# A change to a kernel

A Trainium2 kernel in raw Bass. Each change is traced through the code before it is run; then its result is given, and at the end why.

## The inputs

From the reference program:

~~~python
D_MODEL = 1024
BATCH = 1
SEQ = 512
DEPTH = 2
HEAD_DIM = 64
ROPE_THETA = 10000.0
Q_BLOCK = 128
A_HEADS = 8
A_KV_HEADS = 2
A_WINDOW = 128
B_HEADS = 4
IDX_HEADS = 4
IDX_DIM = 64
IDX_TOPK_MAX = 256
IDX_W_SCALE = (IDX_HEADS * IDX_DIM) ** -0.5
C_HEADS = 4
C_NOPE = 64
C_ROPE = 32
C_V = 64
C_Q_RANK = 256
C_KV_RANK = 128
A_Q = A_HEADS * HEAD_DIM
A_KV = A_KV_HEADS * HEAD_DIM
B_Q = B_HEADS * HEAD_DIM
B_KV = HEAD_DIM
IDX_Q = IDX_HEADS * IDX_DIM
IN_SPLITS = (A_Q, A_KV, A_KV, B_Q, B_KV, B_KV, IDX_Q, IDX_DIM, IDX_HEADS, C_Q_RANK, C_KV_RANK, C_ROPE)
IN_COLS = A_Q + 2 * A_KV + B_Q + 2 * B_KV + IDX_Q + IDX_DIM + IDX_HEADS + C_Q_RANK + C_KV_RANK + C_ROPE
MIX_WIDTH = A_HEADS * HEAD_DIM + B_HEADS * HEAD_DIM + C_HEADS * C_V
N_EXPERTS = 16
N_GROUPS = 4
EXPERTS_PER_GROUP = N_EXPERTS // N_GROUPS
TOP_K = 2
D_EXPERT = 256
DEEPNORM_ALPHA = (2 * DEPTH) ** 0.25
DEEPNORM_BETA = (8 * DEPTH) ** -0.25
LN_EPS = 1e-5
RMS_EPS = 1e-6
N_A_LAYERS = DEPTH // 2
def setup_inputs(seed=0):
    out = dict(first_inputs(seed))
    for name, value in second_inputs(seed + 1).items():
        if name != "x":
            out[name + "_2"] = value
    return out
def setup_inputs(seed=0):
    import zlib
    import numpy as np
    out = dict(_drawn_inputs(seed))
    spreads = {}
    factors = {'attn_sinks': 6.903, 'c_q_norm_g': 8.0, 'c_kv_norm_g': 8.0}
    for name, (base, spread) in spreads.items():
        noise = np.random.default_rng([zlib.crc32(name.encode()), seed]).standard_normal(out[name].shape)
        drawn = base * np.exp(spread * noise) if base else spread * noise
        out[name] = __import__('jax').numpy.asarray(drawn.astype(out[name].dtype))
    for name, factor in factors.items():
        out[name] = (out[name] * factor).astype(out[name].dtype)
    return out
~~~

## The kernel

This version passes the check below. Parts that the changes do not touch are left out, as marked.

~~~python
from contextlib import ExitStack
import numpy as np
import concourse.bass as bass
from concourse import mybir
F32, F32R, I32 = mybir.dt.float32, mybir.dt.float32r, mybir.dt.int32
ALU = mybir.AluOpType
ACT = mybir.ActivationFunctionType
AX = mybir.AxisListType
P, T, D, L = 128, 512, 1024, 2
KD = D // P
NT = T // P
HD = 64
# ... lines 13 to 15 left out
E, TOKG = 16, 4
RING = 2
SLOT = 12 * P + 32
GK = 11
MASKED = -1.0e30
CAUSAL = -1.0e38
TAKEN = -3.0e38
J_ROPE, N_ROPE, J_UP, J_OUT, N_JOBS = 6, 11, 17, 18, 18 + 8
A_ROPE, A_UP, A_OUT, A_ROUTER, A_MOE, N_ACC = 6, 17, 25, 33, 34, 42
UNITS = 64
UNITS_D = 64 * 1
NTILES = 7
SLOTS = NTILES * P
STEPS = 4 * NTILES
M_SLOT, M_UNITS = 1024, 6
C_IOTA, C_UPPER, C_ONES, C_COL = 0, SLOTS, SLOTS + P, SLOTS + 2 * P
C_THR, C_BASE, C_STEP, C_TILE = C_COL + NTILES, C_COL + NTILES + 3, C_COL + NTILES + 7, C_COL + NTILES + 11
# ... lines 33 to 36 left out
def build_program(nc, a, out):
    keys_dram = [nc.dram_tensor(f"keys_scratch_{n}", (P, KD * T), F32R, kind="Internal").ap() for n in ("hi", "lo")]
    with ExitStack() as ctx:
        cursor = [(nc.sbuf_base + 63) // 64 * 64]
        def sb(name, shape, dt=F32):
            size = int(np.prod(shape[1:])) * 4
            t = nc.alloc_sbuf_tensor_at(name, shape, dt, offset=cursor[0])
            cursor[0] += (size + 31) // 32 * 32
            assert cursor[0] <= nc.sbuf_usable_end, name
            return t
        def flat(t):
            return t[:, :, :].rearrange("p k t -> p (k t)")
        def one(ap, i):
            return ap[bass.ds(i, 1)].rearrange("a p n -> (a p) n")
# ... lines 51 to 55 left out
        at_stage = cursor[0]
# ... lines 57 to 69 left out
        ident, ones = sb("ident", [P, P]), sb("ones", [P, 1])
# ... lines 71 to 75 left out
        tabs, tabc = sb("rope_tab", [P, 2, T]), sb("rope_tab_c", [P, T])
        mask_a, mask_c = sb("mask_a", [P, 2 * P]), sb("mask_c", [P, T])
        tri = sb("ties", [P, 16])
# ... lines 79 to 100 left out
        hs_hi, hs_lo = sb("h_hi", [P, GK, T], F32R), sb("h_lo", [P, GK, T], F32R)
        cursor[0] = region1
        xg_hi, xg_lo = sb("x_slots_hi", [P, NTILES, D], F32R), sb("x_slots_lo", [P, NTILES, D], F32R)
        region_s = cursor[0]
# ... lines 105 to 111 stand in the diff
        g_hi, g_lo = sb("gates_hi", [P, NT * E], F32R), sb("gates_lo", [P, NT * E], F32R)
# ... lines 113 to 119 stand in the diff
               [over(at_xs_lo, f"moe_lo{i}", [P, M_SLOT], F32R, 4096 * (i - 3)) for i in range(3, 6)]
        xt_hi, xt_lo = over(at_xs_hi, "x_rows_hi", [P, NT, D], F32R), over(at_xs_lo, "x_rows_lo", [P, NT, D], F32R)
        ht_hi, ht_lo = over(at_xs_hi, "h_turned_hi", [P, 2, 256], F32R, 12288), over(at_xs_lo, "h_turned_lo", [P, 2, 256], F32R, 12288)
        gt2 = over(at_sums, "gates_by_slot", [E, SLOTS])
        gates_t = over(at_rstd, "logits", [E, T])
        slot_row = over(at_rstd, "slot_row", [P, T])
        h_slot, sg_slot = over(at_tmp, "h_slot", [P, 2, 256]), over(at_rot, "silu_slot", [P, 2, 256])
# ... lines 127 to 141 left out
        ps = ctx.enter_context(nc.psum_tensor("ps", [P, 8, T], F32))
        STAT, RB, MB = 2, 3, 4
        sem = lambda name: ctx.enter_context(nc.semaphore(name))
        const_landed, layer_landed, late_landed = sem("const_landed"), sem("layer_landed"), sem("late_landed")
        mask_landed = sem("mask_landed")
        w_landed = [sem(f"w_landed{s}") for s in range(RING)]
        w_hi_done = sem("w_hi_done")
        w_split = sem("w_split")
        acc_full = sem("acc_full")
        acc_free = [sem(f"acc_free{b}") for b in range(RING)]
# ... lines 152 to 162 left out
        ix_full, ix_relu, ix_used = sem("ix_full"), sem("ix_relu"), sem("ix_used")
        s_full, masked, p_exp, p_norm = sem("s_full"), sem("masked"), sem("p_exp"), sem("p_norm")
        pt_full, pt_copied = sem("pt_full"), sem("pt_copied")
# ... lines 166 to 173 stand in the diff
        g_hi_done, g_split = sem("gates_hi_done"), sem("gates_split")
        gt_full, gt_copied, gs_full = sem("gates_t_full"), sem("gates_t_copied"), sem("gates_slot_full")
        row_full, row_copied, selt_ready = sem("slot_row_full"), sem("slot_row_copied"), sem("sel_t_ready")
        gu_hi, gu_lo, gu_used = sem("gate_up_hi"), sem("gate_up_lo"), sem("gate_up_used")
        dn_hi, dn_lo, dn_lo_pool, dn_used = sem("down_hi"), sem("down_lo"), sem("down_lo_pool"), sem("down_used")
        silu_done, h_done = sem("silu_done"), sem("h_done")
# ... lines 180 to 189 left out
        JL, AL = N_JOBS // 2, N_ACC // 2
# ... lines 191 to 203 left out
        def units():
            for t in range(4):
                for h in range(2):
                    for qt in range(NT):
                        r, k0 = slice(64 * h, 64 * h + 64), max(qt - 1, 0)
                        yield dict(q=heads[r, t, qt * P:qt * P + P], keys=[(heads[r, 4, k0 * P:qt * P + P], 0)],
                                   W=(qt - k0 + 1) * P, mask=mask_a[:, (0 if qt else P):2 * P], scale=0.125,
                                   sink=4 * h + t, v=[va[:, b, 64 * h:64 * h + 64] for b in range(k0, qt + 1)],
                                   row=64 * h, tile=t, at=qt * P)
            for h in range(4):
                for qt in range(NT):
                    yield dict(q=qc[0:96, h, qt * P:qt * P + P], keys=[(kc[0:96, h, 0:qt * P + P], 0)],
                               W=(qt + 1) * P, mask=mask_c[:, (3 - qt) * P:T], scale=96 ** -0.5, sink=None,
                               v=[vc[:, b, 64 * h:64 * h + 64] for b in range(qt + 1)],
                               row=64 * (h % 2), tile=6 + h // 2, at=qt * P)
            for h in range(4):
                for qt in range(NT):
                    r = slice(64 * (h % 2), 64 * (h % 2) + 64)
                    yield dict(q=heads[r, 5 + h // 2, qt * P:qt * P + P], keys=[(heads[r, 7, 0:qt * P + P], 0)],
                               W=(qt + 1) * P, mask=maskb[:, qt, 0:(qt + 1) * P], scale=0.125, sink=None,
                               v=[vb[:, b, 0:64] for b in range(qt + 1)],
                               row=64 * (h % 2), tile=4 + h // 2, at=qt * P)
        def units_d(e):
            for h in range(2):
                r = slice(64 * h, 64 * h + 64)
                for c in range(4):
                    cols = slice(c * P, c * P + P)
                    yield dict(q=[dq[r, g, cols] for g in range(3)],
                               keys=[(dq[r, 3, :], 0), (dq[r, 4, cols], T), (dq[r, 5, cols], T + P)],
                               W=T + 2 * P, mask=c, scale=0.125, sink=None,
                               v=[dv[:, b, 3 * P * e + g * P + 64 * h:3 * P * e + g * P + 64 * h + 64]
                                  for b, g in ((0, 0), (1, 0), (2, 0), (3, 0), (c, 1), (c, 2))],
                               row=64 * h, at=c * P)
# ... lines 237 to 242 left out
        DEEP = dict(ring=4, scores=3, exps=2, mix=1, o_hi=2, o_lo=3, banks=(2, 3, 0, 1))
        WIDE = dict(ring=3, scores=2, exps=1, mix=0, o_hi=1, o_lo=1, banks=(2, 4))
        KEY_TILES = [(0, 1, 2), (3, 4, 5), (6, 7)]
        waited = sem("waited")
        def hold(eng, sem_, value):
            eng.wait_ge(sem_, value)
            eng.sem_inc(waited, 1)
        block = ctx.enter_context(nc.Block())
        @block.sync
        def _(sp):
            def load(jp, s, n, src):
                sp.wait_ge(w_split, 2 * jp + s + 1)
                sp.dma_start(stage[:, s, 0:n], src).then_inc(w_landed[s], 16)
# ... lines 256 to 260 left out
            for dst, src in ((flat(tabs), a["tab"]), (tabc[:, :], a["tabc"]),
# ... lines 262 to 264 left out
                sp.dma_start(dst, src).then_inc(const_landed, 16)
            for l in range(L):
                j = l * JL
                sp.wait_ge(place_free, l + 1)
                sp.dma_start(nsink[:, :].rearrange("p (a n) -> p a n", a=1), a["nsink"][bass.ds(l, 1), :].partition_broadcast(P)).then_inc(layer_landed, 16)
                sp.dma_start(cg[:, :], one(a["c_g"], l)).then_inc(layer_landed, 16)
                sp.dma_start(flat(lng), one(a["ln"], l)).then_inc(layer_landed, 16)
# ... lines 272 to 274 left out
                load(j + 2, 1, W_VB, one(a["w_vb"], l))
                with sp.Fori(0, 5) as i:
                    for s in range(2):
                        load(j + 3 + i, s, W_FULL, one(a["w_in"], l * 15 + 4 + s + 2 * i))
                load(j + 8, 0, W_FULL, one(a["w_in"], l * 15 + 14))
                load(j + 8, 1, W_UP, one(a["w_up"], l))
                with sp.Fori(0, 4) as i:
# ... lines 282 to 317 stand in the diff
                if name[0] == "f":
                    n = int(name[3])
                    for g in range(2):
                        first = 1 if n + g == 0 else 0
                        with sp.Fori(first, GK) as i:
                            for s in range(2):
                                load(j + 15 * g + i, s, W_FULL, one(a["f_gu"], n * 44 + g * 22 + s + 2 * i))
# ... lines 325 to 327 left out
                elif name == "pool":
                    for s in range(2):
                        load(j, s, W_FULL, a["p_in"][s])
                    sp.wait_ge(place_free, L + 2)
                    sp.dma_start(flat(cnt), a["p_cnt"]).then_inc(late_landed, 16)
                    sp.dma_start(pgain[:, :], a["p_scale"]).then_inc(late_landed, 16)
# ... lines 334 to 351 left out
            for m in range(0, KD, 2):
                sp.wait_ge(y_final, m + 2)
                sp.dma_start(out[:, m * T:(m + 2) * T], x[:, m:m + 2, :].rearrange("p k t -> p (k t)")).then_inc(out_stored, 16)
            sp.wait_ge(out_stored, 64)
        @block.gpsimd
        def _(pool):
            nc.gpsimd.memset(ones[:, :], 1.0).then_inc(consts_made, 1)
# ... lines 359 to 362 left out
            def add_up(n0, values=None):
                for m in range(1, KD - 2):
                    hold(pool, sq_ready, n0 + m + 1)
                    if values is not None:
                        nc.gpsimd.tensor_tensor(sum1[:, :], values[:, 0, :] if m == 1 else sum1[:, :], values[:, m, :], ALU.add)
                    nc.gpsimd.tensor_tensor(sum2[:, :], sq[:, 0, :] if m == 1 else sum2[:, :], sq[:, m % 2, :], ALU.add)
                    pool.drain().then_inc(sq_used, 2 if m == 1 else 1)
            for l in range(L):
                hold(pool, kr_ready, l + 1)
# ... lines 372 to 380 stand in the diff
            pool.dma_start(dcol[:, :], a["dcol"]).then_inc(pos_landed, 16)
            pool.dma_start(sum1[:, :].bitcast(I32).rearrange("p (a t) -> p a t", a=1), a["pos"].partition_broadcast(P)).then_inc(pos_landed, 16)
            for name in ("ffn0_out", "pool", "pool_out", "ffn1", "ffn1_out", "ffn2"):
                add_up(SQ[name])
            for i, ms in enumerate(KEY_TILES):
                hold(pool, hk_split, ms[-1] + 1)
# ... lines 387 to 401 left out
        def _(pe):
            def three(o, lh, ll, rh, rl_, start, stop):
                pe.matmul(o, lh, rh, start=start, stop=False)
                pe.matmul(o, lh, rl_, start=False, stop=False)
                return pe.matmul(o, ll, rh, start=False, stop=stop)
            def begin(jp, s, ap, b):
                pe.wait_ge(w_split, 2 * jp + s + 1 + RING)
                pe.wait_ge(acc_free[b], ap + 1)
            def job(jp, s, ap, b, hi, lo, K=KD, M=P, waits=None, before=None):
                begin(jp, s, ap, b)
                for k in range(K):
                    if before is not None:
                        before(k)
                    if waits is not None:
# ... lines 416 to 431 left out
            def norm_sums(n0, values=None):
                for m in (None, KD - 2, KD - 1):
# ... lines 434 to 437 left out
                    for q in range(NT):
                        at = slice(q * P, q * P + P)
# ... lines 440 to 497 left out
            def moe(l, c):
                gu0, st0 = l * 4 * STEPS, l * STEPS
                def rows(t):
                    b = 4 + 2 * (t % 2)
                    if t >= 2:
                        pe.wait_ge(xt_split, l * NT + t - 1)
                    for k in range(KD):
                        last = pe.transpose(ps[:, b + k // 4, (k % 4) * P:(k % 4) * P + P], x[:, k, t * P:t * P + P], ident[:, :])
# ... lines 506 to 512 stand in the diff
                for t in range(NT):
                    last = pe.matmul(ps[:, RB, 4 * t + 4:20].rearrange("p (a g) -> p a g", g=4), dc[:, C_ONES:C_ONES + P],
                                     gh[:, 4 * t:4 * t + 4].unsqueeze(1).to_broadcast([P, NT - t, 4]), start=False, stop=t == NT - 1)
                last.then_inc(rank_full, 1)
                rows(2)
                rows(3)
# ... lines 519 to 543 left out
                for i in range(NTILES):
                    last = pe.transpose(ps[:, 2, i * E:i * E + E], gt2[:, i * P:i * P + P], ident[0:E, 0:E])
                last.then_inc(gs_full, 1)
                def gate_up(st, u):
# ... lines 548 to 555 stand in the diff
                    pe.wait_ge(h_done, st0 + st + 1)
                    for f in range(2):
                        last = pe.transpose(ps[:, 2 + st % 2, f * P:f * P + P], h_slot[:, st % 2, f * P:f * P + P], ident[:, :])
                    last.then_inc(ht_full, 1)
                def down(st):
                    tile, e = st // 4, st % 4
# ... lines 562 to 574 stand in the diff
                for u in range(4):
                    gate_up(0, u)
                for st in range(STEPS):
                    for u in range(2):
                        if st + 1 < STEPS:
# ... lines 580 to 585 left out
                def back(m, tiles):
                    for i in tiles:
                        if i == NTILES - 1:
                            pe.wait_ge(ys_split, (l + 1) * NTILES)
# ... lines 590 to 594 left out
                pe.wait_ge(selt_ready, (l + 1) * NTILES)
                pe.wait_ge(ys_split, (l + 1) * NTILES - 1)
# ... lines 597 to 607 left out
            for l in range(L):
# ... lines 609 to 623 left out
                pe.wait_ge(w_split, 2 * (j + 8) + 2 + RING)
# ... lines 625 to 708 left out
            def dilated():
                j, c = JS["dilated"], AS["dilated"]
                def two_pairs(p2):
                    n_rope, n_unit, n_v = L * N_ROPE + p2 * 12, L * UNITS + p2 * 16, p2 * 6
                    for e in range(2):
# ... lines 714 to 731 left out
                        pe.wait_ge(act_copied, L * COPIES + n_v + 6)
# ... lines 733 to 736 left out
                pe.wait_ge(o_split, L * UNITS + 32)
# ... lines 738 to 747 left out
        def _(act):
            copy = lambda o, i: nc.scalar.activation(o, i, ACT.Copy)
            def split(jp, s, n, free_at=None):
# ... lines 751 to 753 left out
                copy(w_hi[:, s, 0:n], stage[:, s, 0:n]).then_inc(w_hi_done, 1)
# ... lines 755 to 788 left out
            def attend(U, c0, F, probs, probs_t, t_bank, o_of, hi_of):
                N = len(U)
                for n in range(F["exps"]):
                    exps(U[n], n, c0, probs, F["ring"])
                for n in range(N + F["o_hi"]):
# ... lines 794 to 796 left out
                    if m >= 0:
                        act.wait_ge(o_full, c0 + m + 1)
                        copy(hi_of(U[m]), o_of(U[m], m)).then_inc(o_hi_done, 1)
                    if n < N:
                        W = U[n]["W"]
# ... lines 802 to 805 left out
                        src = ps[:, tb, 0:W] if W <= T else ps[:, tb:tb + 2, :].rearrange("p b t -> p (b t)")[:, 0:W]
                        copy(probs_t(n)[:, 0:W], src).then_inc(pt_copied, 1)
            def silu_pair(jp, ap, n, s0, s1):
                split(jp + 1, 0, s0, 2 * ap + 1)
                act.wait_ge(gate_scaled, n + 1)
                nc.scalar.activation(sg[:, :], tmp[:, 0, :], ACT.Silu).then_inc(sg_ready, 1)
                split(jp + 1, 1, s1, 2 * ap + 2)
            def down_squares(n0, j1, c1, n_w, n_next, Y=y):
# ... lines 814 to 818 left out
                if n_next is not None:
# ... lines 820 to 822 left out
                    square(n0 + 6 + s, s, Y[:, 6 + s:7 + s, :])
                if n_next is not None:
                    split(j1 + 3, 1, n_next, 2 * (c1 + 3) + 2)
# ... lines 826 to 840 stand in the diff
                    b = 4 + 2 * (t % 2)
                    copy(xt_hi[:, t, :], ps[:, b:b + 2, :].rearrange("p b t -> p (b t)")).then_inc(xt_hi_done, 1)
                for u in range(3):
                    hi(0, u)
                act.wait_ge(gates_ready, l + 1)
                copy(g_hi[:, :], rt[:, 0, :]).then_inc(g_hi_done, 1)
                by_tile = lambda ap: ap.rearrange("p (a n) -> p a n", n=P)
                for k in range(KD):
                    b, at = 4 * (k % 2), slice(k * P, k * P + P)
                    act.wait_ge(xg_full, 4 * (l * KD + k) + 1)
                    copy(xg_hi[:, 0:NT, at], by_tile(ps[:, b, :])).then_inc(xg_by_act, 1)
                    act.wait_ge(xg_full, 4 * (l * KD + k) + 4)
                    copy(xg_lo[:, NT:NTILES, at], by_tile(ps[:, b + 3, 0:SLOTS - T])).then_inc(xg_by_act, 1)
# ... lines 854 to 856 left out
                copy(gt2[:, T:SLOTS], ps[0:E, 1, 0:SLOTS - T]).then_inc(gt_copied, 1)
                act.wait_ge(row_full, l + 1)
                copy(slot_row[:, :], ps[:, 3, :]).then_inc(row_copied, 1)
# ... lines 860 to 864 left out
                for st in range(STEPS):
# ... lines 866 to 868 left out
                    act.wait_ge(ht_full, st0 + st + 1)
                    copy(ht_hi[:, st % 2, :], ps[:, 2 + st % 2, 0:256]).then_inc(ht_hi_done, 1)
# ... lines 871 to 877 left out
                    if st % 4 == 3:
                        tile = st // 4
                        b = 4 + 2 * (tile % 2)
                        act.wait_ge(dn_used, 2 * (st0 + st) + 2)
                        copy(xg_hi[:, tile, :], ps[:, b:b + 2, :].rearrange("p b t -> p (b t)")).then_inc(ys_hi_done, 1)
            for m in range(KD):
                if m % 4 == 0:
                    act.wait_ge(x_landed[m // 4], 16)
                copy(xs_hi[:, m, :], x[:, m, :]).then_inc(xs_hi_done, 1)
# ... lines 887 to 889 left out
            copy(wr_hi[:, :], wr[:, :]).then_inc(wr_hi_done, 1)
            for l in range(L):
                j, c = l * JL, l * AL
                act.preload_act_table(ACT.Exp)
                for i in range(3):
                    split(j + 1 + i // 2, i % 2, (W_FULL, W_KR, W_VA)[i], 2 * c + i + 1)
                    act.wait_ge(acc_full, 2 * c + i + 1)
                    copy(cfeat[:, i, :], ps[:, i % 2, :]).then_inc(c_copied, 1)
# ... lines 898 to 900 left out
                for s, N in ((0, P), (1, 68)):
                    act.wait_ge(acc_full, 2 * c + 5 + s)
                    copy(rot[0:N, s, :], ps[0:N, s, :]).then_inc(v_evacuated, 1)
                    act.drain().then_inc(acc_free[s], 1)
                    split(j + 3, s, W_FULL, 2 * c + 5 + s)
                for s, N, o in ((0, P, va), (1, 68, vb)):
                    act.wait_ge(v_turned, 2 * l + s + 1)
                    copy(flat(o), ps[:, 5 + s, 0:NT * N]).then_inc(act_copied, 1)
# ... lines 909 to 915 left out
                for i in range(3):
                    act.wait_ge(c_tile, 3 * l + i + 1)
                    copy(cs_hi[:, i, :], cfeat[:, i, :]).then_inc(c_hi_done, 1)
                split(j + 9, 0, W_FULL, 2 * c + 17)
                rotate(2 * c + 16, 0, True)
                for i in range(4):
                    act.wait_ge(acc_full, 2 * c + 18 + i)
                    copy(qc[0:64, i, :], ps[0:64, (i + 1) % 2, :]).then_inc(act_copied, 1)
                for i in range(2):
                    act.wait_ge(acc_full, 2 * c + 22 + i)
                    copy(kc[0:64, 2 * i, :], ps[0:64, (i + 1) % 2, :]).then_inc(act_copied, 1)
                    copy(kc[0:64, 2 * i + 1, :], ps[64:128, (i + 1) % 2, :]).then_inc(act_copied, 1)
                    act.drain().then_inc(acc_free[(i + 1) % 2], 1)
                for i in range(2):
                    act.wait_ge(acc_full, 2 * c + 24 + i)
                    copy(vc[:, 2 * i:2 * i + 2, :].rearrange("p a b -> p (a b)"), ps[:, (i + 1) % 2, :]).then_inc(act_copied, 1)
# ... lines 932 to 941 left out
                       lambda un: xs_hi[un["row"]:un["row"] + 64, un["tile"], un["at"]:un["at"] + P])
# ... lines 943 to 1030 left out
        def _(v):
            V = nc.vector
            tt, ts, stt = V.tensor_tensor, V.tensor_scalar, V.scalar_tensor_tensor
# ... lines 1034 to 1099 left out
            def mask_scores(un, n, c0, F, probs):
# ... lines 1101 to 1104 left out
                src = ps[:, bank, 0:W] if F is DEEP else ps[:, bank:bank + 2, :].rearrange("p b t -> p (b t)")[:, 0:W]
# ... lines 1106 to 1109 left out
            def attend(U, c0, F, probs, o_of, hi_of, lo_of, between=None):
# ... lines 1111 to 1117 left out
                for n in range(N + F["o_lo"]):
# ... lines 1119 to 1132 left out
                    if n < N:
                        W = U[n]["W"]
# ... lines 1135 to 1157 left out
            def router(l):
# ... lines 1159 to 1205 left out
                tt(rt[:, 0, :].rearrange("p (t e) -> p t e", e=E), rt[:, 6, :].rearrange("p (t e) -> p t e", e=E),
                   inv.unsqueeze(2).to_broadcast([P, NT, E]), ALU.mult).then_inc(gates_ready, 1)
            def row_low(l, t):
                b = 4 + 2 * (t % 2)
                v.wait_ge(xt_hi_done, l * NT + t + 1)
                tt(xt_lo[:, t, :], ps[:, b:b + 2, :].rearrange("p b t -> p (b t)"), xt_hi[:, t, :].bitcast(F32),
                   ALU.subtract).then_inc(xt_split, 1)
            def slots_of(l, gh):
# ... lines 1214 to 1243 left out
                ts(gid[:, 0:3], tile_g, 3.0, None, ALU.min).then_inc(gid_ready, 1)
# ... lines 1245 to 1249 left out
                for t in range(NT):
                    ts(sel[:, t, :], const(C_IOTA, SLOTS), slot[:, t:t + 1], None, ALU.is_equal).then_inc(sel_ready, 1)
            def experts(l):
                gu0, st0 = l * 4 * STEPS, l * STEPS
                gate = rt[:, 4, 0:4 * NTILES]
                def lo(st, u):
                    if u < 4:
# ... lines 1257 to 1268 stand in the diff
                    lo(0, u)
                by_tile = lambda ap: ap.rearrange("p (a n) -> p a n", n=P)
                for k in range(KD):
                    b, at = 4 * (k % 2), slice(k * P, k * P + P)
                    v.wait_ge(xg_full, 4 * (l * KD + k) + 2)
                    ts(xg_lo[:, 0:NT, at], by_tile(ps[:, b + 1, :]), 1.0, None, ALU.mult).then_inc(xg_by_dve, 1)
                    v.wait_ge(xg_full, 4 * (l * KD + k) + 3)
                    ts(xg_hi[:, NT:NTILES, at], by_tile(ps[:, b + 2, 0:SLOTS - T]), 1.0, None, ALU.mult).then_inc(xg_by_dve, 1)
# ... lines 1277 to 1285 left out
                for st in range(STEPS):
# ... lines 1287 to 1289 left out
                    v.wait_ge(ht_hi_done, st0 + st + 1)
# ... lines 1291 to 1298 left out
                    if 1 <= st <= NTILES:
                        if st == 1:
                            v.wait_ge(row_copied, l + 1)
                        ts(selt[:, st - 1, :], slot_row[:, :], dc[:, C_COL + st - 1:C_COL + st], None, ALU.is_equal).then_inc(selt_ready, 1)
                    if st % 4 == 3:
                        tile = st // 4
                        b = 4 + 2 * (tile % 2)
                        v.wait_ge(ys_hi_done, l * NTILES + tile + 1)
                        tt(xg_lo[:, tile, :], ps[:, b:b + 2, :].rearrange("p b t -> p (b t)"), xg_hi[:, tile, :].bitcast(F32),
                           ALU.subtract).then_inc(ys_split, 1)
# ... lines 1309 to 1312 left out
            def hidden(ap, n, k):
# ... lines 1314 to 1323 left out
                tt(hs_lo[:, bass.ds(k, 1), :], h3, hs_hi[:, bass.ds(k, 1), :].bitcast(F32), ALU.subtract).then_inc(h_ready, 1)
            v.sem_inc(w_split, RING)
# ... lines 1326 to 1330 left out
            for m in range(KD):
                v.wait_ge(xs_hi_done, m + 1)
                tt(xs_lo[:, m, :], x[:, m, :], xs_hi[:, m, :].bitcast(F32), ALU.subtract).then_inc(xs_ready, 1)
# ... lines 1334 to 1337 left out
            tt(wr_lo[:, :], wr[:, :], wr_hi[:, :].bitcast(F32), ALU.subtract).then_inc(wr_ready, 1)
            for l in range(L):
# ... lines 1340 to 1352 left out
                tt(tmp[64:96, 1, :], ps[32:64, 1, :], tabc[32:64, :], ALU.mult).then_inc(acc_free[1], 1)
# ... lines 1354 to 1370 left out
                for i in range(3):
                    v.wait_ge(c_hi_done, 3 * l + i + 1)
                    tt(cs_lo[:, i, :], cfeat[:, i, :], cs_hi[:, i, :].bitcast(F32), ALU.subtract).then_inc(c_ready, 1)
                split(j + 9, 0, W_FULL)
                rope(2 * c + 16, l * N_ROPE + 10, 0, heads[:, 10:11, :], cos, sin)
                for i in range(4):
# ... lines 1377 to 1380 left out
                    tt(tmp[64:96, b, :], ps[96:128, b, :], tabc[96:128, :], ALU.mult).then_inc(acc_free[b], 1)
# ... lines 1382 to 1384 left out
                for n, (qt, h) in enumerate(IX):
                    work, src, wcol = maskb[:, qt, 0:(qt + 1) * P], rl[:, n % 2, 0:(qt + 1) * P], vb[:, qt, 64 + h:65 + h]
                    v.drain()
                    v.wait_ge(ix_relu, l * len(IX) + n + 1)
                    if h == 0:
                        ts(work, src, wcol, None, ALU.mult).then_inc(ix_used, 1)
                    else:
                        stt(work, src, wcol, work, ALU.mult, ALU.add).then_inc(ix_used, 1)
# ... lines 1393 to 1413 left out
                attend(UN, l * UNITS, DEEP, prob, lambda un, n: ps[un["row"]:un["row"] + 64, 6 + n % 2, 0:P],
                       lambda un: xs_hi[un["row"]:un["row"] + 64, un["tile"], un["at"]:un["at"] + P],
                       lambda un: xs_lo[un["row"]:un["row"] + 64, un["tile"], un["at"]:un["at"] + P], between)
                for m in range(KD):
                    if m < 6:
                        split(j + 10 + m // 2, m % 2, W_FULL)
                    v.wait_ge(acc_full, 2 * (c + 12) + m + 2)
                    b = 1 - m % 2
# ... lines 1422 to 1428 stand in the diff
                    if m in (2, 4):
                        split(j + JL, m // 2 - 1, W_FULL)
                    v.wait_ge(acc_full, 2 * c + 34 + m + 1)
                    stt(x[:, m, :], x[:, m, :], ALPHA, ps[:, m % 2, :], ALU.mult, ALU.add).then_inc(acc_free[m % 2], 1)
                layer_norm(3 * l + 2, 2 * l + 2, x, l * 16 + 8)
                v.drain().then_inc(place_free, 1)
            def low_part(name, m):
# ... lines 1436 to 1439 left out
                stt(lo, t, ngain[:, GAIN[name], m:m + 1], hi, ALU.mult, ALU.subtract).then_inc(xs_ready, 1)
# ... lines 1441 to 1504 left out
            def reduce_angles(i):
# ... lines 1506 to 1519 left out
                ts(o, o, PI_BELOW, -PI_BELOW, ALU.min, ALU.max).then_inc(tab_in, 1)
                v.drain()
            def keys_input(ms):
                for m in ms:
                    stt(y[:, m, :], x[:, m, :], ngain[:, GAIN["keys"], m:m + 1], rstd[:, :], ALU.mult, ALU.mult).then_inc(hk_ready, 1)
# ... lines 1525 to 1538 left out
            for m in range(KD):
# ... lines 1540 to 1546 left out
                src = u0
                for i in range(g + 1):
# ... lines 1549 to 1551 left out
                    src = dst
# ... lines 1553 to 1558 left out
                tt(t[:, 0:16], t[:, 0:16], u0[:, 16:32], ALU.subtract).then_inc(c_tile, 1)
                v.wait_ge(k_hi_done, m + 1)
                v.drain()
                tt(po_lo[:, m, :], t, po_hi[:, m, :].bitcast(F32), ALU.subtract).then_inc(k_ready, 1)
            for m in range(KD):
# ... lines 1564 to 1566 left out
                ts(tmp[:, m % 2, :], ps[:, m % 2, :], pgain[:, m:m + 1], None, ALU.mult).then_inc(tile_ready, 1)
                v.wait_ge(xs_hi_done, 8 * FILL["pool_out"] + m + 1)
                v.sem_inc(acc_free[m % 2], 1)
                tt(xs_lo[:, m, :], tmp[:, m % 2, :], xs_hi[:, m, :].bitcast(F32), ALU.subtract).then_inc(xs_ready, 1)
# ... lines 1571 to 1610 left out
def first_constants():
    pos = np.arange(T)
    row = np.arange(P)
    ang = rope_rows(row % 32, HD, pos)
    sign = np.where(row % 64 < 32, -1.0, 1.0).astype(np.float32)[:, None]
    tab = np.stack([np.cos(ang), np.sin(ang) * sign], axis=1)
    angc = rope_rows(row % 16, 32, pos)
    signc = np.where(row % 32 < 16, -1.0, 1.0).astype(np.float32)[:, None]
    tabc = np.where((row % 64 < 32)[:, None], np.cos(angc), np.sin(angc) * signc)
    q, k = np.arange(P)[:, None], np.arange(2 * P)[None, :]
    diff = q + P - k
    mask_a = np.where((diff >= 0) & (diff < P), 0.0, MASKED)
    mask_c = np.zeros((P, T))
    mask_c[:, 3 * P:] = np.where(np.arange(P)[None, :] <= q, 0.0, MASKED)
    j, i = np.arange(4)[:, None], np.arange(4)[None, :]
    tri = np.broadcast_to((i < j).reshape(1, 16), (P, 16))
    t_all = (4 * np.arange(P)[None, :] + np.arange(4)[:, None]).reshape(-1)
    mask_d = np.full((P, 4, T + 2 * P), MASKED)
    for c in range(4):
        d = (4 * np.arange(P) + c)[:, None] - t_all[None, :]
        mask_d[:, c, :T] = np.where((d >= 0) & (d <= P), 0.0, MASKED)
        d = np.arange(P)[:, None] - np.arange(P)[None, :]
        mask_d[:, c, T:T + P] = np.where(d >= 0, 0.0, MASKED)
        mask_d[:, c, T + P:] = np.where((d >= 0) & (d % 4 == 0), 0.0, MASKED)
    inv = (np.float32(10000.0) ** (-np.arange(0, HD, 2, dtype=np.float32) / HD)).astype(np.float32)
    dcol = np.stack([inv[row % 32], sign[:, 0]], axis=1)
# ... lines 1637 to 1648 stand in the diff
    out = first_constants()
    out["xT"] = tiles(i["x"][0].T)
    w_in, w_kr, w_vb, w_up, w_out = [], [], [], [], []
    for l in range(L):
# ... lines 1653 to 1657 left out
        w_vb.append(tiles(cat([bv, iw], axis=1)))
# ... lines 1659 to 1665 left out
        rows = [wo[64 * h:64 * h + 64] for t in range(4) for h in (t, 4 + t)]
        w_out.append(columns(cat(rows + [wo[512:]], axis=0)))
    stack = lambda v: np.ascontiguousarray(np.stack(v))
    out["w_in"], out["w_out"] = np.concatenate(w_in), np.concatenate(w_out)
    out["w_kr"], out["w_vb"], out["w_up"] = stack(w_kr), stack(w_vb), stack(w_up)
    out["w_router"] = tiles(i["w_router"])
    out["rbias"] = i["router_bias"].reshape(1, E)
    out["nsink"] = i["attn_sinks"]
# ... lines 1674 to 1682 stand in the diff
    out["f_gu"] = gu.transpose(1, 4, 0, 3, 2, 5).reshape(-1, P, D)
    dn = i["ffn_w_down_2"].reshape(4, 2, GK, P, KD, P)
    out["f_dn"] = dn.transpose(0, 1, 4, 3, 2, 5).reshape(-1, P, GK * P)
    out["next_in"] = cat([out["w_in"][15:17], out["f_gu"][0:2]])
    out["p_in"], out["p_out"] = columns(i["pool_w_in_2"][0]), columns(i["pool_w_out_2"][0])
    out["p_grp"] = np.concatenate([columns(g) for g in i["pool_w_group_2"][0]])
# ... lines 1689 to 1708 left out
~~~

## The check

Each version is built for the chip and then run in the instruction-level simulator with its race detector on. The run must end, and the outputs must be finite and agree with the reference within bounds. A version can fail by a data race, a semaphore race, a deadlock, NaN or inf, wrong values, a read of memory that it has not written, or a refusal by the build. The simulator fills memory that was never written with NaN and refuses most reads of bytes that still belong to an earlier tile.

## Change 1, to the kernel above

~~~diff
--- before.py
+++ after.py
@@ -105,7 +105,8 @@
         sel = sb("sel", [P, NT, SLOTS], F32R)
         cursor[0] = region_s
         selt = sb("sel_t", [P, NTILES, T], F32R)
-        m_stage = [sb(f"moe_stage{i}", [P, M_SLOT]) for i in (3, 4, 5)]
+        gu_stage = [sb("gate_up_stage1", [P, 4, 512])]
+        dn_stage = [sb("down_stage0", [P, M_SLOT])]
         rt, pairs = sb("router_work", [P, 8, 64]), sb("router_pairs", [P, 2, 256])
         dc = sb("dispatch_consts", [P, C_COLS])
         gid = sb("group_of_tile", [P, 4], I32)
@@ -113,7 +114,16 @@
         def over(t, name, shape, dt=F32, at=0):
             cursor[0] = t + at
             return sb(name, shape, dt)
-        m_stage = [over(at_stage, f"moe_stage{i}", [P, M_SLOT], at=4096 * i) for i in range(3)] + m_stage
+        gu_stage = [over(at_stage, "gate_up_stage0", [P, 4, 512])] + gu_stage
+        dn_stage = dn_stage + [over(at_stage, "down_stage1", [P, M_SLOT], at=8192)]
+        def staged(u):
+            if u < 4:
+                return gu_stage[u // 2][:, :, 256 * (u % 2):256 * (u % 2) + 256]
+            return dn_stage[u - 4][:, :].rearrange("p (c n) -> p c n", c=4)
+        def gate_or_up(st, i):
+            return ps[:, st % 2, :].rearrange("p (f g n) -> p f g n", f=2, g=2)[:, :, i, :]
+        def parts(t):
+            return t[:, :].rearrange("p (c n) -> p c n", c=4)
         m_hi = [over(at_w_hi, f"moe_hi{i}", [P, M_SLOT], F32R, 4096 * i) for i in range(3)] + \
                [over(at_xs_hi, f"moe_hi{i}", [P, M_SLOT], F32R, 4096 * (i - 3)) for i in range(3, 6)]
         m_lo = [over(at_w_lo, f"moe_lo{i}", [P, M_SLOT], F32R, 4096 * i) for i in range(3)] + \
@@ -166,8 +176,9 @@
         o_full, o_hi_done, o_split = sem("o_full"), sem("o_hi_done"), sem("o_split")
         h_ready, c_copied, wr_hi_done = sem("h_ready"), sem("c_copied"), sem("w_router_hi")
         wr_ready, r_tanh, gates_ready = sem("w_router_ready"), sem("router_tanh"), sem("gates_ready")
-        m_landed = [sem(f"moe_landed{i}") for i in range(M_UNITS)]
-        dc_landed, gid_ready = sem("dispatch_consts_landed"), sem("group_of_tile_ready")
+        gu_landed = [sem(f"gate_up_landed{i}") for i in range(2)]
+        dn_landed = [sem(f"down_landed{i}") for i in range(2)]
+        dc_made, gid_ready = sem("dispatch_consts_made"), sem("group_of_tile_ready")
         group_ready, rank_full, sel_ready = sem("group_ready"), sem("rank_full"), sem("sel_ready")
         xt_full, xt_hi_done, xt_split = sem("x_rows_full"), sem("x_rows_hi_done"), sem("x_rows_split")
         xg_full, xg_by_act, xg_by_dve = sem("x_slots_full"), sem("x_slots_by_act"), sem("x_slots_by_dve")
@@ -282,36 +293,41 @@
                     for s in range(2):
                         load(j + 9 + i, s, W_FULL, one(a["w_out"], l * 8 + 2 * i + s))
                 sp.wait_ge(w_split, RING + 2 * (j + JL))
-                sp.dma_start(dc[:, :], a["dispatch"]).then_inc(dc_landed, 16)
                 group = [None] * 3
-                def weights(st, u):
-                    tile, e = st // 4, st % 4
+                def group_of(tile):
+                    if tile < 4:
+                        return tile
+                    if group[tile - 4] is None:
+                        sp.wait_ge(gid_ready, l + 1)
+                        group[tile - 4] = sp.value_load(gid[0:1, tile - 4:tile - 3], min_val=0, max_val=3)
+                    return group[tile - 4]
+                def gate_up_weights(st, i):
                     if st > 0:
-                        if u < 4:
-                            sp.wait_ge(gu_lo, l * 4 * STEPS + 4 * (st - 1) + u + 1)
-                        else:
-                            sp.wait_ge((dn_lo, dn_lo_pool)[u - 4], l * STEPS + st)
-                    if tile < 4:
-                        at = l * E * M_UNITS + (4 * tile + e) * M_UNITS + u
-                    else:
-                        if group[tile - 4] is None:
-                            sp.wait_ge(gid_ready, l + 1)
-                            group[tile - 4] = sp.value_load(gid[0:1, tile - 4:tile - 3], min_val=0, max_val=3)
-                        at = group[tile - 4] * (4 * M_UNITS) + (l * E * M_UNITS + e * M_UNITS + u)
-                    sp.dma_start(m_stage[u][:, :], one(a["w_moe"], at)).then_inc(m_landed[u], 16)
-                for u in range(M_UNITS):
-                    weights(0, u)
-                for u in range(4):
-                    weights(1, u)
+                        sp.wait_ge(gu_lo, l * 4 * STEPS + 4 * (st - 1) + 2 * i + 2)
+                    src = a["w_gu"][bass.ds(group_of(st // 4) * 16 + (l * 64 + st % 4 * 4), 4), :, 512 * i:512 * i + 512]
+                    sp.dma_start(gu_stage[i][:, :, :], src.rearrange("c p n -> p c n")).then_inc(gu_landed[i], 16)
+                def down_weights(st, i):
+                    if st > 0:
+                        sp.wait_ge((dn_lo, dn_lo_pool)[i], l * STEPS + st)
+                    src = a["w_dn"][bass.ds(group_of(st // 4) * 8 + (l * 32 + 4 * i), 4), :, 256 * (st % 4):256 * (st % 4) + 256]
+                    sp.dma_start(staged(4 + i), src.rearrange("c p n -> p c n")).then_inc(dn_landed[i], 16)
+                for i in range(2):
+                    gate_up_weights(0, i)
+                for i in range(2):
+                    down_weights(0, i)
+                for i in range(2):
+                    gate_up_weights(1, i)
                 for st in range(STEPS):
-                    for u in range(4):
+                    for i in range(2):
                         if st + 2 < STEPS:
-                            weights(st + 2, u)
-                    for u in (4, 5):
+                            gate_up_weights(st + 2, i)
+                    for i in range(2):
                         if st + 1 < STEPS:
-                            weights(st + 1, u)
+                            down_weights(st + 1, i)
                 sp.wait_ge(gu_lo, 4 * STEPS * (l + 1))
                 for s in range(2):
+                    if s == 1:
+                        sp.wait_ge(dn_lo_pool, STEPS * (l + 1))
                     load(j + JL, s, W_FULL, one(a["next_in"], 2 * l + s))
             for name in SECOND:
                 j = JS[name]
@@ -372,9 +388,16 @@
                 for h in range(4):
                     nc.gpsimd.tensor_copy(kc[64:96, h, :], krope[64:96, :]).then_inc(kr_copied, 1)
                 add_up(l * 16, x)
+                hold(pool, w_split, RING + 2 * (l + 1) * JL)
+                for at, step, n, base, rows in ((C_IOTA, 1, SLOTS, 0, 0), (C_COL, P, NTILES, 0, 1), (C_THR, P, 3, P, 0), (C_BASE, P, 4, 0, 0),
+                                                (C_STEP, -P, 4, T - P, 0), (C_TILE, 1, 3, 1, 0)):
+                    nc.gpsimd.iota(dc[:, at:at + n], [[step, n]], base=base, channel_multiplier=rows,
+                                   allow_small_or_imprecise_dtypes=True)
+                nc.gpsimd.memset(dc[:, C_ONES:C_ONES + P], 1.0)
+                pool.drain().then_inc(dc_made, 1)
                 for st in range(STEPS):
                     pool.wait_ge(dn_hi, 2 * (l * STEPS + st) + 2)
-                    nc.gpsimd.tensor_tensor(m_lo[5][:, :], m_stage[5][:, :], m_hi[5][:, :].bitcast(F32), ALU.subtract).then_inc(dn_lo_pool, 1)
+                    nc.gpsimd.tensor_tensor(m_lo[5][:, :], dn_stage[1][:, :], m_hi[5][:, :].bitcast(F32), ALU.subtract).then_inc(dn_lo_pool, 1)
                 add_up(l * 16 + 8, x)
             add_up(SQ["ffn0"])
             hold(pool, place_free, L + 1)
@@ -506,7 +529,7 @@
                     last.then_inc(xt_full, 1)
                 rows(0)
                 rows(1)
-                pe.wait_ge(dc_landed, 16 * (l + 1))
+                pe.wait_ge(dc_made, l + 1)
                 pe.wait_ge(group_ready, l + 1)
                 gh = pairs[:, 0, 64:84]
                 pe.matmul(ps[:, RB, 0:20], dc[:, C_UPPER:C_UPPER + P], gh, start=True, stop=False)
@@ -548,8 +571,8 @@
                     pe.wait_ge(gu_lo, gu0 + 4 * st + u + 1)
                     tile, b = st // 4, st % 2
                     for k in (2 * u, 2 * u + 1):
-                        at, w = slice(k * P, k * P + P), slice((k % 2) * T, (k % 2) * T + T)
-                        last = three(ps[:, b, :], xg_hi[:, tile, at], xg_lo[:, tile, at], m_hi[u][:, w], m_lo[u][:, w],
+                        at, w = slice(k * P, k * P + P), slice((k % 2) * P, (k % 2) * P + P)
+                        last = three(ps[:, b, :], xg_hi[:, tile, at], xg_lo[:, tile, at], parts(m_hi[u])[:, :, w], parts(m_lo[u])[:, :, w],
                                      k == 0, k == KD - 1)
                     last.then_inc(gu_used, 1)
                 def turn_h(st):
@@ -562,13 +585,13 @@
                     if e == 0 and tile >= 2:
                         pe.wait_ge(ys_split, l * NTILES + tile - 1)
                     pe.wait_ge(ht_split, st0 + st + 1)
-                    for f in range(2):
-                        pe.wait_ge((dn_lo, dn_lo_pool)[f], st0 + st + 1)
-                        at = slice(f * P, f * P + P)
-                        for i in range(2):
-                            w = slice(i * T, i * T + T)
+                    for i in range(2):
+                        pe.wait_ge((dn_lo, dn_lo_pool)[i], st0 + st + 1)
+                        for f in range(2):
+                            at = slice(f * P, f * P + P)
                             last = three(ps[:, 4 + 2 * (tile % 2) + i, :], ht_hi[:, st % 2, at], ht_lo[:, st % 2, at],
-                                         m_hi[4 + f][:, w], m_lo[4 + f][:, w], e == 0 and f == 0, e == 3 and f == 1)
+                                         parts(m_hi[4 + i])[:, :, at], parts(m_lo[4 + i])[:, :, at],
+                                         e == 0 and f == 0, e == 3 and f == 1)
                         last.then_inc(dn_used, 1)
                 pe.wait_ge(xg_by_act, 2 * (l * KD + KD))
                 pe.wait_ge(xg_by_dve, 2 * (l * KD + KD))
@@ -826,15 +849,15 @@
             def moe(l):
                 gu0, st0 = l * 4 * STEPS, l * STEPS
                 def hi(st, u):
-                    act.wait_ge(m_landed[u], 16 * (st0 + st + 1))
+                    act.wait_ge(gu_landed[u // 2] if u < 4 else dn_landed[u - 4], 16 * (st0 + st + 1))
                     if st > 0 and u < 4:
                         act.wait_ge(gu_used, gu0 + 4 * (st - 1) + u + 1)
                     if st > 0 and u >= 4:
                         act.wait_ge(dn_used, 2 * (st0 + st - 1) + u - 3)
-                    copy(m_hi[u][:, :], m_stage[u][:, :]).then_inc(gu_hi if u < 4 else dn_hi, 1)
+                    copy(parts(m_hi[u]), staged(u)).then_inc(gu_hi if u < 4 else dn_hi, 1)
                 def silu(st):
                     act.wait_ge(gu_used, gu0 + 4 * st + 4)
-                    nc.scalar.activation(sg_slot[:, st % 2, :], ps[:, st % 2, 0:256], ACT.Silu).then_inc(silu_done, 1)
+                    nc.scalar.activation(sg_slot[:, st % 2, :].rearrange("p (f n) -> p f n", f=2), gate_or_up(st, 0), ACT.Silu).then_inc(silu_done, 1)
                 act.preload_act_table(ACT.Silu)
                 for t in range(NT):
                     act.wait_ge(xt_full, l * NT + t + 1)
@@ -1257,12 +1280,12 @@
                         v.wait_ge(gu_hi, gu0 + 4 * st + u + 1)
                     else:
                         v.wait_ge(dn_hi, 2 * (st0 + st) + 1)
-                    tt(m_lo[u][:, :], m_stage[u][:, :], m_hi[u][:, :].bitcast(F32), ALU.subtract)\
+                    tt(parts(m_lo[u]), staged(u), parts(m_hi[u]).bitcast(F32), ALU.subtract)\
                         .then_inc(gu_lo if u < 4 else dn_lo, 1)
                 def hidden_slot(st):
                     v.wait_ge(silu_done, st0 + st + 1)
-                    stt(h_slot[:, st % 2, :], sg_slot[:, st % 2, :], gate[:, st:st + 1], ps[:, st % 2, 256:512],
-                        ALU.mult, ALU.mult).then_inc(h_done, 1)
+                    by_f = lambda t: t[:, st % 2, :].rearrange("p (f n) -> p f n", f=2)
+                    stt(by_f(h_slot), by_f(sg_slot), gate[:, st:st + 1], gate_or_up(st, 1), ALU.mult, ALU.mult).then_inc(h_done, 1)
                 v.wait_ge(g_hi_done, l + 1)
                 tt(g_lo[:, :], rt[:, 0, :], g_hi[:, :].bitcast(F32), ALU.subtract).then_inc(g_split, 1)
                 for u in range(3):
@@ -1422,7 +1445,8 @@
                     stt(x[:, m, :], x[:, m, :], ALPHA, ps[:, b, :], ALU.mult, ALU.add).then_inc(acc_free[b], 1)
                 layer_norm(3 * l + 1, 2 * l + 1, x, l * 16)
                 v.wait_ge(r_tanh, l + 1)
-                v.wait_ge(dc_landed, 16 * (l + 1))
+                v.wait_ge(dc_made, l + 1)
+                ts(dc[:, C_UPPER:C_UPPER + P], mask_a[:, 0:P], 0.0, None, ALU.is_equal)
                 router(l)
                 experts(l)
                 for m in range(KD):
@@ -1637,12 +1661,7 @@
     w = np.array([2, 4, 8, 16])[:, None]
     cnt = np.broadcast_to((1.0 / np.minimum(np.arange(16)[None, :] + 1, w)).reshape(1, 64), (P, 64))
     f = lambda v: np.ascontiguousarray(v, dtype=np.float32)
-    every = lambda v: np.broadcast_to(np.asarray(v, dtype=np.float32)[None, :], (P, len(v)))
-    upper = (row[:, None] < row[None, :])
-    dispatch = np.concatenate([every(np.arange(SLOTS)), upper, np.ones((P, P)), row[:, None] + P * np.arange(NTILES)[None, :],
-                               every([P + 0.5, 2 * P + 0.5, 3 * P + 0.5]), every([0, P, 2 * P, 3 * P]),
-                               every([T - P, T - 2 * P, T - 3 * P, T - 4 * P]), every([0.5, 1.5, 2.5])], axis=1)
-    return dict(dispatch=f(dispatch), tab=f(tab).reshape(P, -1), tabc=f(tabc), mask_a=f(mask_a), mask_c=f(mask_c), tri=f(tri),
+    return dict(tab=f(tab).reshape(P, -1), tabc=f(tabc), mask_a=f(mask_a), mask_c=f(mask_c), tri=f(tri),
                 ident=np.eye(P, dtype=np.float32), mask_d=f(mask_d).reshape(P, -1), dcol=f(dcol), p_cnt=f(cnt))
 def lay_out(i):
     cat = np.concatenate
@@ -1674,9 +1693,10 @@
     cols = lambda v: v.reshape(-1, P).T
     out["c_g"] = stack([cat([cols(i["c_q_norm_g"][l]), cols(i["c_kv_norm_g"][l])], axis=1) for l in range(L)])
     out["ln"] = stack([cat([cols(i[n][l]) for n in ("ln1_g", "ln1_b", "ln2_g", "ln2_b")], axis=1) for l in range(L)])
-    gu = cat([i["w_gate"], i["w_up"]], axis=3).reshape(L * E, 4, 2, P, 512)
-    gu = gu.transpose(0, 1, 3, 2, 4).reshape(L * E, 4, P, D)
-    out["w_moe"] = cat([gu, i["w_down"].reshape(L * E, 2, P, D)], axis=1).reshape(-1, P, D)
+    gu = stack([i["w_gate"], i["w_up"]]).reshape(2, L, E, KD, P, 2, P)
+    out["w_gu"] = gu.transpose(1, 2, 5, 0, 4, 3, 6).reshape(-1, P, D)
+    dn = i["w_down"].reshape(L, 4, 8, P, KD, P)
+    out["w_dn"] = dn.transpose(0, 1, 4, 3, 2, 5).reshape(-1, P, 8 * P)
     out["ngain"] = cat([cols(g) for g in i["norm_gain_2"].reshape(12, D)] + [cols(i["kv_norm_gain_2"])], axis=1)
     F = i["ffn_w_gate_2"].shape[-1]
     gu = stack([i["ffn_w_gate_2"], i["ffn_w_up_2"]]).reshape(2, 4, KD, P, F // P, P)
~~~

### Trace

1. Hunks in order.
 - SBUF: `m_stage` units 3–5 become `gu_stage[1]` (`[P,4,512]`, 8192 B) and `dn_stage[0]` (4096 B). Over `at_stage`, `gate_up_stage0` takes 0–8191 and `down_stage1` takes 8192–12287.
 - Helpers `staged`, `gate_or_up`, `parts`.
 - Semaphores `gu_landed[2]`, `dn_landed[2]`, `dc_made` replace `m_landed[6]`, `dc_landed`.
 - SP: weight loads in pairs, the dispatch DMA removed, a `dn_lo_pool` wait before the s=1 prefetch.
 - Pool: iota and memset into `dc`; its subtraction reads `dn_stage[1]`.
 - PE: `dc_made` wait, gate/up operands by `parts`, down loop order swapped.
 - ACT: `hi`, `silu`. DVE: `lo`, `hidden_slot`, `C_UPPER` made by `ts`.
 - Host: `dispatch` removed; `w_gu`, `w_dn` laid out.

2. Space. Before, three tiles of 4096 B followed `selt`; now 8192+4096 = 12288 B. Growth is zero. The `at_stage` overlay still ends at 12288 B. `SLOT = 12*P+32` = 1568 words = 6272 B per stage slot, so slot 0 covers 0–6271 and slot 1 covers 6272–12543.

3. Host gate/up layout. `stack([gate, up])` reshapes to (g, L, E, KD, P, f, n), since D=1024=KD*P and D_EXPERT=256=2*P. Transpose (1,2,5,0,4,3,6) gives (L,E,f,g,P,KD,n), and `reshape(-1,P,D)` makes row index l*64+e*4+f*2+g, columns k*128+n. `gate_up_weights` takes 4 rows from group*16 + l*64 + (st%4)*4: expert group*4+e at 4 rows each gives 16 per group. Columns 512i..512i+511 are k = 4i..4i+3. Staged chunk c = 2f+g. `staged(u)` takes columns 256*(u%2), so u=0 holds k 0,1; u=3 holds k 6,7. Correct.

4. Gate/up matmul. `m_hi[u]` is viewed (c, n=256), where n covers two k's of 128; `w` is (k%2)*128. The moving operand is [P,4,128], 512 columns in order f,g,n. Output `ps[:, b, :]` is [P,512] against a rhs with free shape [4,128]. Is the shape mismatch a refusal? The passing code writes `ps[:, RB, 4*t+4:20].rearrange(...)` with a 3-D rhs to match, which suggests a matched shape might be wanted. Yet elsewhere in the same code, operand shapes differ: the passing `copy(xt_hi[:, t, :], ...)` rearranges to match, and `square(..., Y[:, 6+s:7+s, :])` cannot be seen. `copy(cfeat[:, i, :], ps[:, i % 2, :])` matches. `tt(hs_lo[:, bass.ds(k, 1), :], h3, ...)` matches by name. A matmul has 512 elements on each side, and the output's own pattern is a walk of 512. The machine streams N columns, so the value is unambiguous; what a builder check demands is not printed. Nothing shown states a refusal.

5. Output decoding. Bank column = c*128+n with c=2f+g. `gate_or_up(st, i)` rearranges (f g n), picks g=i: shape [P,2,128]. Gate is g=0, up is g=1. `sg_slot` is viewed (f,n), 256 long. `hidden_slot` multiplies silu(gate), the per-partition gate and up; h columns f*128+n, as `turn_h` expects. `stt` has one PSUM tensor input (up) and `gate` in SBUF. Correct.

6. Down layout. `w_down` (L,E,256,D) reshapes to (L,4,8,P,KD,P): the 8 is (e,f), since 4 experts×2 halves. Transpose (0,1,4,3,2,5) gives (L,group,KD,P,ef,n); rows l*32+group*8+kd, columns ef*128+n. `down_weights` takes 4 rows at +4i and columns 256*e, giving c = output block 4i+c and 256 columns f*128+n. PE takes `parts(m_hi[4+i])[:, :, f*128:...]`, [P,4,128], output columns c*128+n in bank 4+2*(tile%2)+i, so output d = 512i+128c+n. The contraction is over the hidden row f. Flags: for each i its own bank starts at e=0,f=0 and stops at e=3,f=1. The banks are separate, so swapping loops is safe.

7. `dn_used` counts: one increment per i now, formerly per f: 2 per step. ACT waits `2*(st0+st-1)+u-3`: u=4 needs 1, after i=0 is finished with `m_hi[4]`; u=5 needs 2. The outer unit wait moves with it. The DVE's `lo(st,4)` overwrites `m_lo[4]` after `dn_hi` of 2*(st0+st)+1, which follows ACT's wait. Pool likewise at +2. Good.

8. Stage reuse. `gate_up_weights(st,i)` waits `gu_lo >= 112l+4(st-1)+2i+2`. For st=1,i=0 it needs 2: units 0,1 of st 0 subtracted; i=1 needs 4. DVE reads after ACT's `hi` (its wait on `gu_hi`), so both readers are finished. For `down_weights(st,0)` it is `dn_lo >= 28l+st`; for i=1 `dn_lo_pool`. ACT's reads precede through `dn_hi`. SP order: gu(0), dn(0), gu(1), then per st gu(st+2), dn(st+1). gu(2) needs `gu_lo` for st 1, while dn(1) is queued behind it. Does consumption of gu(1) need dn(1)? The former order was the same, units 0–3 of st+2 before 4,5 of st+1, so no new cycle if the left-out loops keep their order. The half-pair granularity is new: gu(2),i=0 needs units 0,1 of st 1, which the former order needed as well for u=0,1. The initial three units u<3 are converted early; unit 3 lies in `gu_stage[1]`, and `gu_lo`=4 is needed for gu(1),i=1, as formerly for unit 3 of weights(1,3).

9. One difference: units 2 and 3 now share a DMA. gu(1) for unit 2 needs unit 3 of st 0 converted. Unit 3's `m_hi[3]` lies over `at_xs_hi`, where `xt_hi` sits, so it converts only after the gather. Conversion of unit 2 of st 1 also needs `gu_used` from st 0, after the gather. No loop arises.

10. Semaphore race on landings. `gu_landed[i]` waited at 16*(st0+st+1) by ACT; DMA st+1 issues only after `gu_lo` of st, which follows ACT's wait. For u=2 and u=3 the two waits are the same value. One DMA in flight per semaphore. Fine.

11. First overwrite of `at_stage`. `gate_up_stage0` and `down_stage1` (8192–12287, in slot 1) follow `sp.wait_ge(w_split, RING + 2*(j+JL))`, unchanged. `gate_up_stage1` and `down_stage0` sit where m_stage3–5 sat, past the same wait. After the loop, slot 0 load (0–6271) overlaps only `gate_up_stage0`, covered by `gu_lo` 112(l+1). Slot 1 (6272–12543) overlaps `down_stage1`, read by Pool; the added wait `dn_lo_pool >= 28(l+1)` covers it. `load` for s=0 of `W_FULL` at 1024 words fits in slot 0. But `load` waits on `w_split` with jp=j+JL, s: 2(j+JL)+1, already met; formerly slot 1 overlapped m_stage1 and 2, read only by ACT and DVE. Closed.

12. `dc` producers. Pool waits `hold(pool, w_split, RING + 2*(l+1)*JL)`; j=l*JL, so 2+2(j+JL), the same value as SP's DMA guard. So Pool's writes start where the DMA write did. Can Pool reach it without a cycle? `add_up(l*16, x)` runs before, following `sq_ready` for layer_norm of the attention output. w_split to RING+2(j+JL) comes from splits of j+10..12 in m<6, before `layer_norm`. With JL=13, the last job is j+12, giving 2+2(j+13). Reached. Then Pool waits `dn_hi`, needing ACT, fed by SP; DVE's router waits `dc_made`, needing only `w_split` and `sq_ready`. `add_up` ends before `layer_norm` finishes. No cycle.

13. `dc` overlap with attention-era tiles: the region from `region_s` was written at the same guard by DMA, but were all readers of those bytes ordered through w_split? The same count guards it, and DVE's attention work precedes those splits. PE and ACT reads reach DVE via `acc_full` waits. Pool's read of the count inherits the same. In layer 1, `dc` readers of layer 0 (PE, DVE) finished well before. Also `mask_a` is a constants tile outside the region; diff read for columns 0–127: d=q+128-k, with k<128, is ≥1, and mask is 0 where d<128, i.e. k>q, and MASKED elsewhere. `is_equal 0.0` gives 1 for k>q: row<column, equal to `upper`. Exact.

14. `C_UPPER` consumer: DVE's unwaited `ts` writes it, and PE reads after `group_ready`, incremented by a later DVE instruction in `router`/`slots_of`. The `ts` carries no increment of its own. DVE is strict FIFO and later instructions in order; does a later increment publish an earlier write? The code relies on `v.drain()` in `router` in between; those lines are left out. The router's chained computations need a wait or an explicit drain to be ordered, so a drain before `group_ready` is likely. The DVE write is disjoint from Pool's C_ONES and C_IOTA ranges, and comes after `dc_made` anyway.

15. iota values. C_COL: base 0, step P, multiplier 1: row+128i, matching. C_THR: 128,256,384 instead of 128.5, 256.5, 384.5. C_BASE: 0,128,256,384. C_STEP: 384,256,128,0 from T-P step -P, matching. C_TILE: 1,2,3 instead of 0.5,1.5,2.5. Does integer shift alter the compare? A count over 128 needs a second tile: count > 128.5 means count ≥129; with 128 under `is_gt`, count >128 is the same, but under `is_ge` count 128 would change. C_TILE: value > 0.5 means ≥1; threshold 1 needs `is_ge` or `is_lt`. So the shifts run opposite ways: thr 128.5→128 is equivalent under `is_gt`, and 0.5→1 under `is_ge`. The `slots_of` lines that use them are left out and unchanged by the diff. The author chose different directions for each, which fits THR used with `is_gt` and TILE with `is_ge` or `is_lt`, as integer inputs allow.

16. Iota legality: F32 output with `allow_small_or_imprecise_dtypes=True`; values to 895 exact. C_ONES memset on Pool before `drain`. The Trainium skill names `iota` as GpSimd work. Is `dc` F32? Its default is F32. Patterns `[[step, n]]` with negative step -128 are plain.

17. DMA shape: dst [P,4,512], src "c p n -> p c n" with n contiguous: 128 outermost, 512 descriptors of 2 KiB in all. `staged(4+i)` is [P,4,256]. Runtime group via `bass.ds(expr,4)`: max 3*16+64+12 = 124, +4 = 128 = row count L*E*4. Down max 24+32+4+4=64, rows 64. In bounds. F32 throughout.

18. Weighing. The layouts, counts and overlays all close. Riskiest is the `C_UPPER` write read by PE, closed by `group_ready` through DVE order with drains that are unseen, and the rounded thresholds. The Pool read of `down_stage1` is closed by `sp.wait_ge(dn_lo_pool, STEPS * (l + 1))`. Forecast: it runs through and agrees.

Verdict before the run: it passes the check (chance of passing: 77 in 100).

### Result

The version passed the check. It also gave the right result on a Trainium2 chip.

## Why change 1 passed

A near version failed with a data race:

~~~text
RaceCondition: Single-core race (core 0)
WRITE(w_stage_52) without proper synchronization with prior op WRITE(down_stage1_112) that updates down_landed1 to 448, but this WRITE only waited on down_landed1 >= 432. Both are SDMA packets (numbered per (queue, engine) ring, over the whole run, in the order their producers registered them): prior is packets on HWDGE queue of SP (qSPDynamicHW) engines 0,1,2,3,4,5,6,7,8,9,10,11,12,13,14,15 (#151 on engine 0); current is packets on HWDGE queue of SP (qSPDynamicHW) engines 0,1,2,3,4,5,6,7,8,9,10,11,12,13,14,15 (#153 on engine 0): same ring (engine 0), but no packet from #151 up to (not includi [cut]
[cut]
~~~

From that version to this one:

~~~diff
--- before.py
+++ after.py
@@ -327,4 +327,6 @@
                 sp.wait_ge(gu_lo, 4 * STEPS * (l + 1))
                 for s in range(2):
+                    if s == 1:
+                        sp.wait_ge(dn_lo_pool, STEPS * (l + 1))
                     load(j + JL, s, W_FULL, one(a["next_in"], 2 * l + s))
             for name in SECOND:
~~~

The easiest place to break is the handover of the stage bytes to the next layer's weights. `down_stage1` now lies at 8192 to 12287 B over `at_stage`. With `SLOT = 12 * P + 32`, slot 1 starts at 6272 B, so a 1024-word load there ends at 10367 B and overlaps it. `sp.wait_ge(gu_lo, 4 * STEPS * (l + 1))` counts only gate and up conversions, so it says nothing about the last down load.

The near version lacked only the `dn_lo_pool` wait. Its message names that pair: `WRITE(w_stage_52)` against `WRITE(down_stage1_112)`, which takes `down_landed1` to 448 = 16 × 28, while only 432 = 16 × 27 was waited for. The missing order is that of the last down load, st = 27 of layer 0.

`sp.wait_ge(dn_lo_pool, STEPS * (l + 1))` requires 28 Pool subtractions. The 28th waits `dn_hi` of 56, and ACT's copy behind that waits `dn_landed[1]` for 448. This orders both the landing and the last reads.

Before the change only units 0 to 2, all gate or up, lay over `at_stage`, so `gu_lo` was enough. The rule comes from the message; the Trainium skill (DMA: Bandwidth & Descriptors) also says that DMAs on one queue are not ordered and the completion semaphore is.

The trace in hindsight. Step 11 decided it: it found slot 1 over `down_stage1` and closed it with the `dn_lo_pool` wait of 28(l+1). It treats the hazard as Pool's read; the message names the two DMA writes, and the same wait closes both.

Step 4 does not show that "operand shapes differ": the copies it then quotes have matching shapes, [P, 1024] to [P, 1024] for `xt_hi`, and [P, T] to [P, T] for `cfeat`. The pass settles its doubt about a [P, 512] output with a [P, 4, 128] operand.

Step 14 rested on unseen drains before `group_ready`, and step 15 guessed the comparisons in left-out `slots_of` lines. The pass found no race and no wrong value for these inputs. Step 18 ranks `C_UPPER` as riskiest; the near run shows that the stage handover was the place that broke.

To carry over. To carry over: when staging buffers are regrouped over a shared region, check for each buffer under the next load that the wait before it covers that buffer's own last landing and read, directly or through earlier waits, since a count of its sibling units need not cover it.
